# A change to a kernel

A Trainium2 kernel in raw Bass. Each change is traced through the code before it is run; then its result is given, and at the end why.

## The inputs

From the reference program:

~~~python
D_MODEL = 1024
BATCH = 1
SEQ = 1024
DEPTH = 1
DEC_BATCH = 8
DEC_SEQ = 8
PAST_LEN = 8192
PAGE_SIZE = 128
EPS = 1e-6
CONV_W = 4
LRU_WIDTH = D_MODEL
LRU_BLOCKS = 16
LRU_BLOCK = LRU_WIDTH // LRU_BLOCKS
LRU_C = 8.0
GLA_HEADS = 4
GLA_DK = D_MODEL // (2 * GLA_HEADS)
GLA_DV = D_MODEL // GLA_HEADS
GLA_RANK = 16
GLA_TAU = 16.0
GLA_CHUNK = 64
SSD_HEADS = 16
SSD_HEADDIM = D_MODEL // SSD_HEADS
SSD_WIDTH = SSD_HEADS * SSD_HEADDIM
SSD_GROUPS = 2
SSD_STATE = 64
SSD_CHUNK = 64
SSD_CONV_CH = SSD_WIDTH + 2 * SSD_GROUPS * SSD_STATE
MEM_TOKENS = 256
XA_HEADS = 4
XA_HD = D_MODEL // XA_HEADS
D_FF = 256 * (-(-(8 * D_MODEL) // (3 * 256)))
N_BRANCH = 3
IN_SIZES = (LRU_WIDTH, LRU_WIDTH,
            GLA_HEADS * GLA_DK, GLA_HEADS * GLA_DK, GLA_HEADS * GLA_DV, GLA_HEADS * GLA_DV, GLA_RANK,
            SSD_WIDTH, SSD_CONV_CH, SSD_HEADS,
            N_BRANCH * D_MODEL)
N_IN = sum(IN_SIZES)
kernel_name = 'hybrid_lru_gla_ssd_decoder_step'
~~~

The reference program's inputs, by name, type and shape:

~~~text
x_prompt: float32 [1, 1024, 1024]
x_sample: float32 [8, 8, 1024]
mem_prompt: float32 [1, 256, 1024]
state_lru_h: float32 [1, 8, 1024]
state_lru_conv: float32 [1, 8, 3, 1024]
state_gla_S: float32 [1, 8, 4, 128, 256]
state_ssd_h: float32 [1, 8, 16, 64, 64]
state_ssd_conv: float32 [1, 8, 3, 1280]
cache_mem_k: float32 [1, 8, 256, 4, 256]
cache_mem_v: float32 [1, 8, 256, 4, 256]
norm_mix: float32 [1, 1024]
w_in: float32 [1, 1024, 10528]
lru_conv_w: float32 [1, 4, 1024]
lru_conv_b: float32 [1, 1024]
lru_wa: float32 [1, 16, 64, 64]
lru_ba: float32 [1, 1024]
lru_wx: float32 [1, 16, 64, 64]
lru_bx: float32 [1, 1024]
lru_lambda: float32 [1, 1024]
w_lru_out: float32 [1, 1024, 1024]
gla_w_alpha: float32 [1, 16, 512]
gla_b_alpha: float32 [1, 512]
gla_norm: float32 [1, 256]
w_gla_out: float32 [1, 1024, 1024]
ssd_conv_w: float32 [1, 4, 1280]
ssd_conv_b: float32 [1, 1280]
ssd_dt_bias: float32 [1, 16]
ssd_a_log: float32 [1, 16]
ssd_d: float32 [1, 16]
ssd_norm: float32 [1, 1024]
w_ssd_out: float32 [1, 1024, 1024]
w_mix_out: float32 [1, 1024, 1024]
norm_xattn: float32 [1, 1024]
norm_mem: float32 [1, 1024]
w_xq: float32 [1, 1024, 1024]
w_xk: float32 [1, 1024, 1024]
w_xv: float32 [1, 1024, 1024]
w_xo: float32 [1, 1024, 1024]
norm_ffn: float32 [1, 1024]
w_ffn_gate: float32 [1, 1024, 2816]
w_ffn_up: float32 [1, 1024, 2816]
w_ffn_down: float32 [1, 2816, 1024]
norm_final: float32 [1024]
~~~

## The kernel

This version passes the check below. Parts that the changes do not touch are left out, as marked.

~~~python
from contextlib import ExitStack
import concourse.bass as bass
from concourse import mybir
F32 = mybir.dt.float32
F32R = mybir.dt.float32r
ALU = mybir.AluOpType
ACT = mybir.ActivationFunctionType
AX_X = mybir.AxisListType.X
P = 128
D = 1024
DT = D // P
LP = 1024
NB = 8
LS = 8
TS = NB * LS
T = LP + TS
TT = LP // P
# ... lines 18 to 26 left out
XH, XD = 4, 256
# ... lines 28 to 36 left out
R_NMIX, R_NX, R_NFFN, R_NFIN, R_NMEM, R_NSSD, R_GLA, NROW = 40, 41, 42, 43, 44, 45, 46, 47
Q_CONV, Q_CW, Q_CB, QROW = 0, 24, 28, 29
def plan():
    w, jobs = [], ["pk0", "pk1"] + [f"xt{c}" for c in range(TT + 1)]
    def use(tiles, *names):
        jobs.extend(names)
        if len(tiles) == 2 and len(w) % SLOTS == SLOTS - 1:
            tiles = tiles[::-1]
        w.extend((*tile, names[-1]) for tile in tiles)
# ... lines 46 to 49 left out
    for t in range(DT):
        use([("in", C_LX + t * P)], f"lx{t}")
        use([("in", C_LG + t * P)], f"lg{t}")
        jobs.extend([f"lr{t}", f"li{t}"])
    jobs.append("lt")
# ... lines 55 to 57 left out
    for h in range(GH):
        jobs.append(f"ga{h}")
# ... lines 60 to 62 left out
        jobs.append(f"gt{h}")
        for v in range(2):
            use([("in", C_R + h * DV + v * P)], f"gr{h}_{v}")
        jobs.extend(f"go{h}_{c}" for c in range(TT + 1))
    out_jobs(1, "gla_out")
    jobs.append("dtt")
    for t in range(CT):
        use([("in", C_XBC + t * P)], f"sx{t}")
        if t:
            jobs.append(f"st{t - 1}")
    for t in range(DT):
# ... lines 74 to 87 stand in the diff
        if t in (4, 5):
            jobs.append(f"mt{t - 4}")
    for t in range(DT):
        use([("xk", t * P)], f"mk{t}")
        if t == 1:
            jobs.append("xn")
        if t == 6:
            jobs.append("kt0")
    for t in range(DT):
        use([("xv", t * P)], f"mv{t}")
        if t == 1:
            jobs.append("kt1")
        if t == 3:
            jobs.append("vt0")
    jobs.append("vt1")
    for t in range(DT):
        use([("xq", t * P)], f"xq{t}")
    jobs.append("xs0")
    for c in range(TT + 1):
        if c + 1 < TT:
            jobs.append(f"xs{c + 1}")
        if c == TT:
            jobs.append(f"xs{c}")
        jobs.extend([f"xp{c}", f"xv{c}"])
    for t in range(DT):
        use([("xo", t * P)], f"xo{t}")
    jobs.append("fn")
# ... lines 115 to 120 left out
    jobs.extend(f"yt{c}" for c in range(TT + 1))
    return w, jobs
# ... lines 123 to 128 left out
def build(nc, ins, outs, stop=99):
    I, O = ins, outs
    ctx = ExitStack()
    with ctx:
        def sb(name, shape, dt=F32):
            return ctx.enter_context(nc.sbuf_tensor(name, shape, dt))
        def sem(name):
            return ctx.enter_context(nc.semaphore(name))
# ... lines 137 to 140 left out
        HALF = 4 * DT * T
        Hh = at("Hh", [P, DT, T], F32R, 0)
        Hl = at("Hl", [P, DT, T], F32R, HALF)
        Yh = at("Yh", [P, DT, T], F32R, 2 * HALF)
        Yl = at("Yl", [P, DT, T], F32R, 3 * HALF)
# ... lines 146 to 159 left out
        ones = sb("ones", [P, P])
# ... lines 161 to 167 left out
        YT = sb("YT", [P, T // 2])
        rmask = YT[:].bitcast(mybir.dt.bfloat16)
        PV = sb("PV", [P, DT, NROW])
# ... lines 171 to 174 left out
        NSC = sb("NSC", [P, DT])
        LAM = sb("LAM", [P, 4, DT])
        EPSC = sb("EPSC", [P, 1])
        ST = sb("ST", [P, 48])
        def wk(i, n=WT, off=0):
            return WK[:, i * WT + off:i * WT + off + n]
        PS = ctx.enter_context(nc.psum_tensor("PS", [P, 2, 3, 512], F32))
        PM = ctx.enter_context(nc.psum_tensor("PM", [P, 2, 512], F32))
        DTK = wk(7, 288).rearrange("p (s c h) -> p s c h", s=2, c=TT + 1)
        H_ssd = wk(7, 512, 288)
        CBM = wk(7, 256, 800)
        DBC = wk(7, SH, 1056)
        DTB, ALOG = wk(7, SH, 1072), wk(7, SH, 1088)
        DAB = wk(6, 128, D)
# ... lines 189 to 192 left out
        def EC(c):
            return wk(4, 32, D + 48 * (c % 2))
        def WJ(c):
# ... lines 196 to 201 stand in the diff
            if g == 0:
                return Ylf[0:n, :, c * P:c * P + n]
            return wk(6)[0:n, 0:8 * n].rearrange("p (h i) -> p h i", h=8)
# ... lines 205 to 231 left out
        z_scr = nc.dram_tensor("z_scr", ((TT + 1) * P, D), F32, kind="Internal").ap()
# ... lines 233 to 247 left out
        def ready(eng, name):
            n = JOB[name]
            eng.wait_ge(ps_ready[n % 2], n // 2 + 1)
        def read(eng, name):
            n = JOB[name]
            eng.wait_ge(ps_free[n % 2], n // 2 + 1)
        def free_set(eng, name):
            n = JOB[name]
            if n >= 2:
                eng.wait_ge(ps_free[n % 2], n // 2)
        def branch_done(eng, b):
# ... lines 259 to 262 left out
            else:
                eng.wait_ge(S("sy_lo"), 2 * (TT + 1))
        def sum_stored(eng, b, t):
            eng.wait_ge(S(f"m_put{t % 2}"), 16 * (b * DT // 2 + t // 2 + 1))
        def pset(name):
            return PS[:, JOB[name] % 2]
        def done(ins, name):
            ins.then_inc(ps_ready[JOB[name] % 2], 1)
        def freed(ins, name):
            ins.then_inc(ps_free[JOB[name] % 2], 1)
        n_stores = [0]
        sems = {}
        def S(name):
            if name not in sems:
                sems[name] = sem(name)
            return sems[name]
        def seqs(ap):
            return ap[:, LP:T].rearrange("p (b l) -> p b l", b=NB)
        def bc(ap, n):
            return ap.unsqueeze(2).broadcast_to([ap.shape[0], ap.shape[1], n])
        def mid(ap, n):
            return ap.unsqueeze(1).broadcast_to([ap.shape[0], n, ap.shape[1]])
# ... lines 285 to 304 left out
            def link(ins):
                chain[0] += 1
                ins.then_inc(masks, 1)
                pool.wait_ge(masks, chain[0])
# ... lines 309 to 383 left out
        def _(pe):
# ... lines 385 to 409 left out
            def turn(out, in_, n):
                return pe.transpose(out, in_, ident[0:n, 0:n])
# ... lines 412 to 462 left out
            for h in range(GH):
# ... lines 464 to 502 left out
                for c in range(TT + 1):
# ... lines 504 to 506 left out
                    free_set(pe, name)
                    cols = slice(c * P, c * P + n)
                    pe.matmul(pset(name)[0:n, 1, 0:n], KT[:, cols], QT[:, cols], start=True, stop=True)\
                        .then_inc(S("att"), 1)
                    if c < TT:
                        for i in range(2):
# ... lines 513 to 515 left out
                            pe.matmul(PM[:, 0, 0:256] if i == 0 else pset(name)[:, 2, 0:256],
# ... lines 517 to 532 left out
                    else:
# ... lines 534 to 537 left out
                        for b in range(NB):
                            e = h * 24 + 16 + b
                            pe.wait_ge(S("s_upd"), e - 1)
                            pe.matmul(PM[:, 0, 0:256] if b % 2 == 0 else pset(name)[:, 2, 0:256], KEm[:, b, :], V[0:TS, c, :],
# ... lines 542 to 554 left out
            bT, cT = wk(0), wk(1)
            b_tok = wk(2).rearrange("p (c n) -> p c n", c=TT + 1)
            pe.wait_ge(S("dt_in"), 64)
            free_set(pe, "dtt")
            for c in range(TT + 1):
                n = P if c < TT else TS
                mm = turn(pset("dtt")[0:n, 0, c * SH:(c + 1) * SH], wk(6)[0:SH, c * P:c * P + n], SH)
            done(mm, "dtt")
            def turn_tile(name, src):
                free_set(pe, name)
                for c in range(TT + 1):
                    n = P if c < TT else TS
                    mm = turn(pset(name)[0:n, c // 4, (c % 4) * P:(c % 4 + 1) * P], src[:, c * P:c * P + n], P)
                done(mm, name)
            for t in range(CT):
                done(project(f"sx{t}", FIRST_W["in", C_XBC + t * P], Hh, Hl), f"sx{t}")
                if t:
                    pe.wait_ge(S("s_act"), t)
                    turn_tile(f"st{t - 1}", wk(4) if t - 1 < DT else bT)
            for t in range(DT + 1):
# ... lines 575 to 579 left out
                else:
                    free_set(pe, "qt")
                    pe.wait_ge(S("sconv"), CT)
                    for k in range(CT):
                        mm = turn(pset("qt")[0:27, k // 4, (k % 4) * P:(k % 4 + 1) * P], CQ[:, k, :], P)
                    done(mm, "qt")
            def sums(c):
                n = P if c < TT else TS
                cols = slice(c * P, c * P + n)
                le, gt = (m_le, m_gt) if c < TT else (s_le, s_gt)
                da = DTK[0:n, 1, c, :]
                if c == 0:
                    pe.wait_ge(S("s_act"), CT)
                    pe.wait_ge(S("dt_done"), 1)
                    read(pe, f"st{CT - 2}")
# ... lines 595 to 600 stand in the diff
                    pe.matmul(PM[:, 0, 32:48], ones[:], da, start=True, stop=True)
# ... lines 602 to 611 stand in the diff
                name = f"ss{q}"
                pe.wait_ge(S("r"), q + 1)
                free_set(pe, name)
                m = 512 // n
                for i in range(8 // m):
                    mm = pe.matmul(pset(name)[0:n, i, :].rearrange("p (h i) -> p h i", i=n), gt[:],
                                   RM(q)[:, i * m:(i + 1) * m], start=True, stop=True)
                done(mm, name)
            def products(q):
                c, g = divmod(q, 2)
                n = P if c < TT else TS
                cols = slice(c * P, c * P + n)
                name = f"sy{q}"
                pe.wait_ge(S("m"), q + 1)
                pe.wait_ge(S("xdt"), q + 1)
                free_set(pe, name)
                ps = pset(name)
                if c < TT:
                    if q >= 2:
                        read(pe, f"sy{q - 2}")
                    else:
                        pe.wait_ge(S("h_zero"), 1)
                    pe.matmul(ps[0:n, 1, :], cT[64 * g:64 * g + 64, cols], H_ssd[64 * g:64 * g + 64],
                              start=True, stop=True)
                    pe.matmul(ps[64 * g:64 * g + 64, 2, :].rearrange("p (k w) -> p k w", k=4),
                              b_tok[0:n, c, 64 * g:64 * g + 64], XW(q), start=True, stop=True)
                for h in range(8):
                    mm = pe.matmul(ps[0:n, 0, h * HD:(h + 1) * HD], RM(q)[:, h], XDT(q)[:, h // 2, h % 2],
                                   start=True, stop=True)
# ... lines 641 to 661 stand in the diff
                mm = turn(pset("po")[:, 0, k * P:(k + 1) * P], H_ssd[:, k * P:(k + 1) * P], P)
            done(mm, "po")
# ... lines 664 to 669 stand in the diff
                pe.wait_ge(S(f"h_in{b % 2}"), 16 * 2 * (b // 2 + 1))
                free_set(pe, name)
                for k in range(4):
                    mm = turn(pset(name)[:, 0, k * P:(k + 1) * P], wk(0, P, b % 2 * 512 + k * P), P)
                done(mm, name)
            turn_state(0)
            for b in range(NB):
                name = f"ub{b}"
                pe.wait_ge(S("bm"), b + 1)
                free_set(pe, name)
# ... lines 680 to 686 left out
                for g in range(2):
                    mm = pe.matmul(PM[0:TS, g, :], CZ[64 * g:64 * g + 64, b, :],
# ... lines 689 to 691 left out
                read(pe, f"ub{b}")
                free_set(pe, name)
                for k in range(4):
# ... lines 695 to 705 stand in the diff
                return
            def sum_squares(i, k):
                pe.wait_ge(S("nrm_sq"), i * DT + k + 1)
                for c in range(TT + 1):
                    n = P if c < TT else TS
                    mm = pe.matmul(PM[0:n, 0, c:c + 1], wk(4 + k % 2)[:, c * P:c * P + n], ones[:, 0:1],
                                   start=(k == 0 and c == 0), stop=(k == DT - 1), skip_group_check=True)
                mm.then_inc(S("nrm_mm"), 1)
            def spread(i, name):
                pe.wait_ge(S("nrm_rs"), i + 1)
                free_set(pe, name)
                for c in range(TT + 1):
                    n = P if c < TT else TS
                    mm = pe.matmul(pset(name)[:, c // 3, c % 3 * P:c % 3 * P + n],
                                   ST[0:n, c:c + 1].broadcast_to([n, P]), ident[0:n, 0:n], start=True, stop=True)
                done(mm, name)
            def turn_memory(i):
                name = f"mt{i}"
                pe.wait_ge(S("mem_scaled"), 2)
                free_set(pe, name)
                for k in range(DT):
                    mm = turn(pset(name)[:, k // 4, k % 4 * P:(k % 4 + 1) * P], MV[:, i, k * P:(k + 1) * P], P)
                done(mm, name)
            def project_memory(name, w):
                pe.wait_ge(w_split, w + 1)
                free_set(pe, name)
# ... lines 732 to 736 left out
            def turn_kv(name, src, last):
                read(pe, last)
                free_set(pe, name)
                for m in range(2):
                    for t in range(4):
                        mm = turn(pset(name)[:, m, t * P:(t + 1) * P], src[:, t, m * P:(m + 1) * P], P)
# ... lines 743 to 777 left out
            def scores(c):
                name = f"xs{c}"
                free_set(pe, name)
# ... lines 781 to 789 left out
            def turn_probs(c):
# ... lines 791 to 793 left out
                free_set(pe, name)
                for k in range(DT):
                    mm = turn(pset(name)[:, k // 4, k % 4 * P:k % 4 * P + n], Pr(c)[0:n, k * P:(k + 1) * P], n)
                done(mm, name)
            def attend(c):
                name = f"xv{c}"
                read(pe, f"xp{c}")
                free_set(pe, name)
# ... lines 802 to 894 left out
        def _(act):
            chain = [0]
            def link(ins):
                chain[0] += 1
                ins.then_inc(act_chain, 1)
                act.wait_ge(act_chain, chain[0])
# ... lines 901 to 967 left out
            for c in range(TT + 1):
# ... lines 969 to 972 left out
                link(act.activation(wk(5 + c % 2)[0:n, 0:D], wk(3 + c % 2)[0:n, 0:D], ACT.Square,
                                    accum_out=ST[0:n, c:c + 1]))
                act.wait_ge(S("eps"), 1)
                act.activation(ST[0:n, c:c + 1], ST[0:n, c:c + 1], ACT.Sqrt, bias=EPSC[0:n],
                               scale=1.0 / D).then_inc(S("x_std"), 1)
# ... lines 978 to 987 left out
            act.activation(LAM[:, 0], LAM[:, 0], ACT.Exp, scale=-1.0).then_inc(S("lam_exp"), 1)
# ... lines 989 to 991 left out
            for t in range(DT):
# ... lines 993 to 1007 left out
                act.activation(wk(6)[:, 0:T], wk(5)[:, 0:T], ACT.Square).then_inc(S("g_sq"), 1)
                if t == 0:
                    act.wait_ge(S("sc"), 1)
                all_groups(f"lr{t}", wk(2), ACT.Tanh, bias=SC[:, t, 1:2], scale=0.5)
                link(act.activation(wk(3)[:, 0:T], wk(2)[:, 0:T], ACT.Tanh, bias=SC[:, t, 0:1], scale=SC[:, t, 0:1]))
                act.activation(wk(2)[:, 0:T], wk(2)[:, 0:T], ACT.Exp, bias=NSC[:, t:t + 1],
                               scale=NSC[:, t:t + 1]).then_inc(S("a"), 1)
                all_groups(f"li{t}", wk(4), ACT.Tanh, bias=SC[:, t, 2:3], scale=0.5)
                act.wait_ge(S("g_inner"), t + 1)
                act.activation(wk(6)[:, 0:T], wk(6)[:, 0:T], ACT.Tanh, scale=GELU_C).then_inc(S("g_tanh"), 1)
                act.wait_ge(S("u_var"), t + 1)
                act.activation(wk(3)[:, 0:T], wk(3)[:, 0:T], ACT.Sqrt, scale=0.25).then_inc(S("u_mult"), 1)
                act.wait_ge(S("y"), t + 1)
                act.activation(Yh[:, t], wk(5)[:, 0:T], ACT.Copy).then_inc(S("y_hi"), 1)
# ... lines 1022 to 1056 left out
            for h in range(GH):
# ... lines 1058 to 1075 left out
                act.activation(A[3], A[1], ACT.Exp, scale=1.0 / 16).then_inc(S("gl_exp"), 1)
                act.wait_ge(S("gl_d"), h + 1)
                act.activation(A[0], A[0], ACT.Exp, scale=-1.0 / 16).then_inc(S("gl_ed"), 1)
# ... lines 1079 to 1103 left out
                for c in range(TT + 1):
# ... lines 1105 to 1119 left out
                    st = ST[0:n, 24 + q % 2:25 + q % 2]
                    link(act.activation(on(c)[0:n], pset(name)[0:n, 0, 0:DV], ACT.Square, accum_out=st))
                    act.activation(st, st, ACT.Sqrt, bias=EPSC[0:n], scale=1.0 / DV).then_inc(S("g_std"), 1)
# ... lines 1123 to 1126 left out
                for v in range(2):
                    act.activation(Yh[:, 2 * h + v], RS[v], ACT.Copy).then_inc(S("gy_hi"), 1)
            branch_done(act, 1)
            act.dma_start(wk(6)[0:SH, 0:T], dt_scr).then_inc(S("dt_in"), 16)
            act.dma_start(DTB, I["ssd_dt_bias"].broadcast_to([P, SH])).then_inc(S("dt_in"), 16)
            act.dma_start(ALOG, I["ssd_a_log"].broadcast_to([P, SH])).then_inc(S("dt_in"), 16)
            act.dma_start(DBC, I["ssd_d"].broadcast_to([P, SH])).then_inc(S("dt_in"), 16)
# ... lines 1134 to 1141 left out
            act.activation(DT0, DT0, ACT.Exp, scale=-1.0).then_inc(S("dt_exp"), 1)
# ... lines 1143 to 1150 left out
            def copy_turned(name, dst, scale=1.0):
                ready(act, name)
                act.activation(dst[:, 0:8].rearrange("p (a c) n -> p a (c n)", a=2), pset(name)[:, 0:2, :],
                               ACT.Copy, scale=scale)
                freed(act.activation(dst[0:TS, 8], pset(name)[0:TS, 2, 0:P], ACT.Copy, scale=scale), name)
# ... lines 1156 to 1160 left out
            def put_x(t):
                if t < DT:
# ... lines 1163 to 1165 left out
                    copy_turned(f"st{t}", dst, 0.5)
                    put_turned(f"st{t}", dst, x_scr, t, "x_put")
                else:
                    copy_turned(f"st{t}", b_tok)
            for t in range(CT):
# ... lines 1171 to 1182 left out
                act.activation(wk(5)[:, 0:T], wk(4)[:, 0:T], ACT.Tanh, scale=0.5).then_inc(S("s_th"), 1)
            def put_z(t):
# ... lines 1185 to 1188 left out
                put_turned(f"zt{t}", dst, z_scr, t, f"z_put{t % 2}")
            act.wait_ge(S("s_act"), CT)
            act.wait_ge(S("x_put"), 32 * DT)
            for t in range(DT):
# ... lines 1193 to 1196 left out
                for g, (t0, n) in enumerate(GROUPS):
                    ins = act.activation(wk(3 + t % 2)[:, t0:t0 + n], pset(name)[:, g, 0:n], ACT.Tanh, scale=0.5)
# ... lines 1199 to 1203 left out
                tails = [wk(7, 768, 288)[0:27], YT[0:27, 0:512]]
# ... lines 1205 to 1209 left out
                for tail, cols in zip(tails, (slice(0, 768), slice(768, SCC))):
                    store(O["p_ssd_conv"][0, 0, :, cols], tail[0:3])
                    store(O["s_ssd_conv"][0].rearrange("b k f -> (b k) f")[:, cols], tail[3:27])
            put_z(DT - 1)
            for i in range(2):
                act.wait_ge(S(f"z_put{i}"), 32 * 4)
            act.wait_ge(stored, 16 * n_stores[0])
# ... lines 1217 to 1223 stand in the diff
                half = slice(g * 512, (g + 1) * 512)
                act.dma_start(wk(3)[0:n, half], x_scr[c * P:c * P + n, half]).then_inc(S(f"xs_in{g}"), 16)
            def state_in(b):
                src = I["state_ssd_h"][0, b].rearrange("(g k h) p n -> g (h p) k n", g=2, k=4)
                dst = wk(0, 512, b % 2 * 512).rearrange("p (k g n) -> p k g n", k=4, g=2)
                for g in range(2):
                    act.dma_start(dst[:, :, g], src[g]).then_inc(S(f"h_in{b % 2}"), 16)
# ... lines 1231 to 1235 left out
            def exp_sums(c):
                n = P if c < TT else TS
                m = 16 if c < TT else 128
                act.wait_ge(S("sums"), c + 1)
                act.activation(EC(c)[0:n], PM[0:n, 0, 0:32], ACT.Exp)
                act.activation(EL(c), PM[:, 0, 32:32 + m], ACT.Exp).then_inc(S("sc_exp"), 1)
            def exp_decays(q):
                n = P if q < 2 * TT else TS
                name = f"ss{q}"
                m = 512 // n
                ready(act, name)
                for i in range(8 // m):
# ... lines 1248 to 1284 stand in the diff
            n_stores[0] += 2
            state_out(O["p_ssd_h"][0, 0], wk(2, 512), stored)
            SO = [wk(6, 512, 512), wk(4, 512, 512)]
            def copy_state(b):
                name = f"si{b}"
                ready(act, name)
                if b + 2 < NB:
                    state_in(b + 2)
# ... lines 1293 to 1298 left out
            for b in range(NB + 1):
                if b < NB:
                    copy_state(b)
                if b:
                    name = f"uc{b - 1}"
                    ready(act, name)
                    if b >= 3:
                        act.wait_ge(S(f"h_put{(b - 1) % 2}"), 32 * ((b - 1) // 2))
                    freed(act.activation(SO[(b - 1) % 2], pset(name)[:, 0, :], ACT.Copy), name)
                    read(act, name)
                    state_out(O["s_ssd_h"][0, b - 1], SO[(b - 1) % 2], S(f"h_put{(b - 1) % 2}"))
            act.wait_ge(S("si_mm"), NB)
            act.activation(YI[0][0:TS], PM[0:TS, 0, :], ACT.Copy)
            act.activation(YI[1][0:TS], PM[0:TS, 1, :], ACT.Copy).then_inc(S("yi"), 1)
# ... lines 1313 to 1321 stand in the diff
                return
            for t in range(DT - 2, DT):
                sum_stored(act, 2, t)
# ... lines 1325 to 1328 left out
            def load_xt(t):
                cols = slice(t * P, (t + 1) * P)
                act.dma_start(XT[:, t % 2, 0:TT], I["x_prompt"][0, :, cols].rearrange("(c p) f -> p c f", p=P))\
                    .then_inc(S(f"xt_in{t % 2}"), 16)
                act.dma_start(XT[0:TS, t % 2, TT], I["x_sample"].rearrange("b l f -> (b l) f")[:, cols])\
# ... lines 1334 to 1341 left out
            def square(i, k):
                if k >= 2:
                    act.wait_ge(S("nrm_mm"), i * DT + k - 1)
                act.activation(wk(4 + k % 2)[:, 0:T], X[:, k], ACT.Square).then_inc(S("nrm_sq"), 1)
            def roots(i):
                act.wait_ge(S("nrm_mm"), (i + 1) * DT)
                act.activation(ST[:, 0:TT], PM[:, 0, 0:TT], ACT.Sqrt, bias=EPSC[:], scale=1.0 / D)
                act.activation(ST[0:TS, TT:TT + 1], PM[0:TS, 0, TT:TT + 1], ACT.Sqrt, bias=EPSC[0:TS], scale=1.0 / D)\
# ... lines 1350 to 1359 left out
            for t in range(DT):
# ... lines 1361 to 1364 left out
                if t == 1:
                    act.wait_ge(S("mem_in"), 16)
                    for i in range(2):
                        link(act.activation(wk(i)[:, 0:D], MV[:, i], ACT.Square, accum_out=ST[:, 30 + i:31 + i]))
                    act.activation(ST[:, 30:32], ST[:, 30:32], ACT.Sqrt, bias=EPSC[:], scale=1.0 / D)\
# ... lines 1370 to 1411 left out
            def probs(c):
# ... lines 1413 to 1417 left out
                for h in range(XH):
                    ins = act.activation(Pr(c)[0:n, h * M:(h + 1) * M], pset(name)[0:n, h // 2, h % 2 * M:(h % 2 + 1) * M],
                                         ACT.Exp, bias=ST[0:n, 32 + 4 * (c % 2) + h:33 + 4 * (c % 2) + h],
                                         scale=XD ** -0.5,
                                         accum_out=ST[0:n, 40 + 4 * (c % 2) + h:41 + 4 * (c % 2) + h])
# ... lines 1423 to 1492 left out
            for c in range(TT + 1):
# ... lines 1494 to 1498 left out
                freed(act.activation(wk(c % 2)[0:n, 0:D], pset(name)[0:n, 0:2].rearrange("p a c -> p (a c)"), ACT.Copy,
                                     scale=ST[0:n, c:c + 1]), name)
# ... lines 1501 to 1507 left out
        def _(dve):
            chain = [0]
            def link(ins):
                chain[0] += 1
                ins.then_inc(dve_chain, 1)
                dve.wait_ge(dve_chain, chain[0])
            def stt(out, in0, scalar, in1, op0, op1):
                return dve.scalar_tensor_tensor(out=out, in0=in0, scalar=scalar, in1=in1, op0=op0, op1=op1)
            MUL, ADD, SUB = ALU.mult, ALU.add, ALU.subtract
# ... lines 1517 to 1552 left out
            def lo_x(c):
                n = P if c < TT else TS
                dve.wait_ge(S("h_hi"), c + 1)
                dve.tensor_tensor(Hl[:, :, c * P:c * P + n], wk(7)[:, 0:DT * n].rearrange("p (k t) -> p k t", k=DT),
                                  Hh[:, :, c * P:c * P + n].bitcast(F32), SUB).then_inc(S("h_lo"), 1)
# ... lines 1558 to 1593 left out
            dve.tensor_scalar(SC[:, :, 1:3], PV[:, :, R_BA:R_BX + 1], 0.5, None, MUL).then_inc(S("sc"), 1)
# ... lines 1595 to 1599 left out
            for t in range(DT):
# ... lines 1601 to 1609 left out
                stt(TZ, U, 1.0, TZ, ADD, MUL).then_inc(S("u_var"), 1)
# ... lines 1611 to 1623 left out
                stt(G, GP, 0.5, U, MUL, MUL).then_inc(S("y"), 1)
# ... lines 1625 to 1636 left out
            dve.tensor_scalar(LAM[:, 3, 0:GH], PV[:, 0:GH, R_GLA], -1.0, None, MUL).then_inc(S("nb"), 1)
            def chunks(ap, size):
                return ap.rearrange("p (a c) -> p a c", c=size)
            for h in range(GH):
# ... lines 1641 to 1678 left out
                for v in range(2):
                    name = f"gr{h}_{v}"
                    dve.wait_ge(S("gr_th"), 2 * h + v + 1)
                    for g, (t0, n) in enumerate(GROUPS):
                        ins = stt(RS[v][:, t0:t0 + n], RS[v][:, t0:t0 + n], 1.0, pset(name)[:, g, 0:n], ADD, MUL)
                    freed(ins, name)
                    read(dve, name)
                    link(dve.tensor_scalar(RS[v], RS[v], PV[:, 4 + v, R_GLA:R_GLA + 1], 0.5, MUL, MUL))
                read(dve, f"gt{h}")
                dve.tensor_tensor(KEm, mid(KEt[0:TS, 8], NB), bc(seqcol[:], DK), MUL).then_inc(S("kem"), 1)
                def gate_o(c):
# ... lines 1690 to 1693 left out
                    dve.tensor_tensor(r, PM[:, 1, 0:256].rearrange("p (v t) -> p v t", v=2)[:, :, 0:n],
                                      r, MUL).then_inc(S("ymul"), 1)
                def update(e, part, b=None):
# ... lines 1697 to 1699 left out
                    stt(new, old, ST[:, i:i + 1], part, MUL, ADD)\
                        .then_inc(S("s_upd"), 1)
                    dve.wait_ge(S("s_upd"), e + 1)
                for c in range(TT + 1):
# ... lines 1704 to 1709 left out
                    if c < TT:
                        if c:
                            ready(dve, f"go{h}_{c - 1}")
                        update(24 * h + 2 * c, PM[:, 0, 0:256])
                        dve.wait_ge(S("inter"), h * TT + c + 1)
                        update(24 * h + 2 * c + 1, pset(name)[:, 2, 0:256])
                    else:
                        for b in range(NB):
# ... lines 1718 to 1720 left out
                            update(24 * h + 16 + b, PM[:, 0, 0:256] if b % 2 == 0 else pset(name)[:, 2, 0:256], b)
                    dve.wait_ge(S("g_std"), q + 1)
                    st = ST[0:n, 24 + q % 2:25 + q % 2]
                    link(dve.reciprocal(st, st))
                    freed(dve.tensor_scalar(on(c)[0:n], pset(name)[0:n, 0, 0:DV], st, None, MUL), name)
# ... lines 1726 to 1728 left out
                for v in range(2):
                    dve.wait_ge(S("gy_hi"), 2 * h + v + 1)
                    ins = dve.tensor_tensor(Yl[:, 2 * h + v], RS[v], Yh[:, 2 * h + v].bitcast(F32), SUB)
# ... lines 1732 to 1749 left out
            link(stt(dt, tl[2], 2.0, tl[1], MUL, ADD))
# ... lines 1751 to 1760 left out
            for t in range(CT):
                read(dve, f"sx{t}")
                if 1 <= t <= DT:
                    ready(dve, f"st{t - 1}")
# ... lines 1765 to 1769 left out
                ins = stt(wk(4)[:, 0:T], wk(5)[:, 0:T], 1.0, wk(4)[:, 0:T], ADD, MUL)
# ... lines 1771 to 1774 left out
            for t in range(DT):
                name = f"sz{t}"
                dve.wait_ge(S("z_th"), t + 1)
                zt = wk(3 + t % 2)
# ... lines 1779 to 1785 stand in the diff
                return ap.rearrange("p (h d) -> p h d", d=HD)
            def tile_sums(c):
                n = P if c < TT else TS
                le = m_le if c < TT else s_le
# ... lines 1790 to 1796 stand in the diff
                n = P if c < TT else TS
                le = m_le if c < TT else s_le
                dve.tensor_tensor(RM(q), bc(DTK[0:n, 1, c, 8 * g:8 * g + 8], n), mid(le[:], 8), MUL)\
                    .then_inc(S("r"), 1)
            def matrices(q):
                c, g = divmod(q, 2)
                n = P if c < TT else TS
                dve.wait_ge(S("cbm"), c + 1)
                read(dve, f"ss{q}")
                dve.tensor_tensor(RM(q), RM(q), mid(CBM[0:n, g * P:g * P + n], 8), MUL).then_inc(S("m"), 1)
# ... lines 1807 to 1810 left out
            def outputs(q):
                c, g = divmod(q, 2)
                n = P if c < TT else TS
                hs = slice(8 * g, 8 * g + 8)
# ... lines 1815 to 1821 stand in the diff
                if c < TT:
                    kept = mark(dve.tensor_tensor(heads(st), heads(st), bc(EL(c)[64 * g:64 * g + 64, hs], HD), MUL))
                dve.wait_ge(dve_chain, y_state)
                y_sum = mark(dve.tensor_tensor(y, y, ps[0:n, 0, :], ADD))
                if c < TT:
                    dve.wait_ge(dve_chain, kept)
                    freed(dve.tensor_tensor(st, st, ps[64 * g:64 * g + 64, 2, :], ADD), name)
# ... lines 1829 to 1831 left out
                if c < TT:
                    ins.then_inc(S("x_used"), 1)
                    dve.wait_ge(S("x_used"), q + 1)
# ... lines 1835 to 1864 stand in the diff
            ins.then_inc(S("dab"), 1)
            decay_steps(0)
# ... lines 1867 to 1882 stand in the diff
                if b >= 2:
                    ready(dve, f"ub{b - 2}")
                    ready(dve, f"uc{b - 2}")
# ... lines 1886 to 1894 left out
                ready(dve, f"ub{b}")
                freed(dve.tensor_tensor(new, new, pset(f"ub{b}")[:, 0, :], ADD), f"ub{b}")
            q = 2 * TT
# ... lines 1898 to 1912 stand in the diff
                return
            for k in range(DT):
                dve.wait_ge(S("mi_hi"), k + 1)
                dve.tensor_tensor(Hl[:, k], wk(k)[:, 0:T], Hh[:, k].bitcast(F32), SUB).then_inc(S("mi_lo"), 1)
# ... lines 1917 to 1924 left out
            for i in range(2):
# ... lines 1926 to 1929 left out
                for a in range(2):
                    ins = dve.tensor_tensor(wk(7, 512, a * 512).rearrange("p (k m) -> p k m", k=4),
                                            pset(name)[:, a, :].rearrange("p (k m) -> p k m", k=4),
                                            PV[:, 4 * a:4 * a + 4, R_NMEM:R_NMEM + 1].broadcast_to([P, 4, P]), MUL)
# ... lines 1934 to 1938 left out
                dve.tensor_tensor(MNl[:, :, i * P:(i + 1) * P], wk(7, D).rearrange("p (k m) -> p k m", k=DT),
                                  MNh[:, :, i * P:(i + 1) * P].bitcast(F32), SUB).then_inc(S("mem_lo"), 1)
            inverses(0)
            read(dve, "xn")
            for k in range(DT):
# ... lines 1944 to 1946 left out
                link(stt(dst, X[:, k], PV[:, k, R_NX:R_NX + 1], wk(6)[:, 0:T], MUL, MUL))
                link(dve.tensor_copy(Hh[:, k], dst))
                dve.tensor_tensor(Hl[:, k], dst, Hh[:, k].bitcast(F32), SUB).then_inc(S("nrm_lo"), 1)
# ... lines 1950 to 1959 left out
            def probs(c):
                n = P if c < TT else TS
                read(dve, f"xs{c}")
                sums = ST[0:n, 40 + 4 * (c % 2):44 + 4 * (c % 2)]
                link(dve.reciprocal(sums, sums))
                p = Pr(c)[0:n].rearrange("p (h m) -> p h m", h=XH)
                dve.tensor_tensor(p, p, bc(sums, M), MUL).then_inc(S("x_p"), 1)
            def outputs(c):
# ... lines 1968 to 1970 left out
                for a in range(2):
                    cols = slice(c * P, c * P + n)
                    ins = dve.tensor_tensor(Hl[:, 4 * a:4 * a + 4, cols],
                                            pset(name)[:, a, :].rearrange("p (k t) -> p k t", k=4)[:, :, 0:n],
                                            Hh[:, 4 * a:4 * a + 4, cols].bitcast(F32), SUB)
# ... lines 1976 to 2000 left out
            for k in range(DT + 1):
                if k < DT:
                    if k >= 2:
                        dve.wait_ge(S("nrm_lo"), DT + k - 1)
                    stt(wk(4 + k % 2)[:, 0:T], X[:, k], PV[:, k, R_NFFN:R_NFFN + 1], wk(6)[:, 0:T], MUL, MUL)\
# ... lines 2006 to 2010 left out
            def gain(t):
                dve.wait_ge(S("nrm_sq"), 2 * DT + t + 1)
                dve.tensor_scalar(X[:, t], X[:, t], PV[:, t, R_NFIN:R_NFIN + 1], None, MUL).then_inc(S("gained"), 1)
            for c in range(FC + 1):
                for i in range(2 if c < FC else 0):
# ... lines 2016 to 2032 left out
                    dve.tensor_tensor(Fl[:, c % 2, i], h, Fh[:, c % 2, i].bitcast(F32), SUB).then_inc(S("f_lo"), 1)
# ... lines 2034 to 2057 left out
    ins = {name: nc.dram_tensor(f"in_{name}", arrays[f"in_{name}"].shape, F32, kind="ExternalInput").ap()
           for name in _INS}
# ... lines 2060 to 2063 left out
~~~

## The check

Each version is built for the chip and then run in the instruction-level simulator with its race detector on. The run must end, and the outputs must be finite and agree with the reference within bounds. A version can fail by a data race, a semaphore race, a deadlock, NaN or inf, wrong values, a read of memory that it has not written, or a refusal by the build. The simulator fills memory that was never written with NaN and refuses most reads of bytes that still belong to an earlier tile.

## Change 1, to the kernel above

~~~diff
--- before.py
+++ after.py
@@ -74,14 +74,14 @@
         use([("in", C_Z + t * P)], f"sz{t}")
         jobs.append(f"zt{t - 1}" if t else "qt")
     jobs.append(f"zt{DT - 1}")
-    jobs.append("ss0")
+    jobs.extend(["ss0", "ss1"])
     for q in range(2 * TT):
-        jobs.extend([f"sy{q}"] + ([f"ss{q + 1}"] if q + 1 < 2 * TT else []) + [f"sn{q}"])
+        jobs.extend([f"sy{q}"] + ([f"ss{q + 2}"] if q + 2 < 2 * TT else []))
     jobs.extend(["po", "si0"])
     for b in range(NB):
         jobs.extend([f"ub{b}"] + ([f"si{b + 1}"] if b + 1 < NB else []) + [f"uc{b}"])
     q = 2 * TT
-    jobs.extend([f"ss{q}", f"sy{q}", f"ss{q + 1}", f"sn{q}", f"sy{q + 1}", f"sn{q + 1}"])
+    jobs.extend([f"ss{q}", f"ss{q + 1}", f"sy{q}", f"sy{q + 1}"])
     out_jobs(2, "ssd_out")
     for t in range(DT):
         use([("mix", t * P)], f"mx{t}")
@@ -196,6 +196,8 @@
             return wk(4, 16, D + 48 * (c % 2) + 32)
         def EL(c):
             return wk(4, 16, D + 96 + 16 * (c % 2)) if c < TT else wk(3, 128, D)
+        def YZ(q):
+            return wk(4, 512, q % 2 * 512)[0:P if q < 2 * TT else TS]
         def RM(q):
             c, g = divmod(q, 2)
             n = P if c < TT else TS
@@ -595,6 +597,10 @@
                 else:
                     pe.wait_ge(S("sc_exp"), c)
                     pe.wait_ge(S("cbm"), c)
+                def c_dot_b(g):
+                    return pe.matmul(PM[0:n, 0, 160 + g * P:160 + g * P + n], bT[64 * g:64 * g + 64, cols],
+                                     cT[64 * g:64 * g + 64, cols], start=True, stop=True)
+                c_dot_b(0).then_inc(S("cb0"), 1)
                 pe.matmul(PM[0:n, 0, 0:16], le[:], da, start=True, stop=True)
                 pe.matmul(PM[0:n, 0, 16:32], gt[:], da, start=True, stop=True)
                 if c < TT:
@@ -602,10 +608,8 @@
                 else:
                     pe.wait_ge(S("dab"), 1)
                     pe.matmul(PM[:, 0, 32:160], ones[0:n], DAB[0:n], start=True, stop=True)
-                for g in range(2):
-                    mm = pe.matmul(PM[0:n, g, 256:256 + n], bT[64 * g:64 * g + 64, cols], cT[64 * g:64 * g + 64, cols],
-                                   start=True, stop=True)
-                mm.then_inc(S("sums"), 1)
+                pe.wait_ge(S("cb0"), c + 1)
+                c_dot_b(1).then_inc(S("sums"), 1)
             def decays(q):
                 n = P if q < 2 * TT else TS
                 gt = m_gt if q < 2 * TT else s_gt
@@ -641,21 +645,24 @@
                 done(mm, name)
             def turn_y(q):
                 n = P if q < 2 * TT else TS
-                name = f"sn{q}"
                 pe.wait_ge(S("y_norm"), q + 1)
-                free_set(pe, name)
+                if q:
+                    pe.wait_ge(S("sy_lo"), q)
                 for k in range(4):
-                    mm = turn(pset(name)[:, 0, k * P:k * P + n], wk(4)[0:n, 512 + k * P:512 + (k + 1) * P], n)
-                done(mm, name)
+                    mm = turn(PM[:, 1, k * P:k * P + n], YZ(q)[:, k * P:(k + 1) * P], n)
+                mm.then_inc(S("y_turned"), 1)
             sums(0)
             decays(0)
+            decays(1)
             for q in range(2 * TT):
                 if q % 2 == 0:
                     sums(q // 2 + 1)
                 products(q)
-                if q + 1 < 2 * TT:
-                    decays(q + 1)
-                turn_y(q)
+                if q:
+                    turn_y(q - 1)
+                if q + 2 < 2 * TT:
+                    decays(q + 2)
+            turn_y(2 * TT - 1)
             read(pe, f"sy{2 * TT - 1}")
             free_set(pe, "po")
             for k in range(4):
@@ -664,6 +671,7 @@
             pe.wait_ge(S("cz"), 1)
             pe.wait_ge(S("sc_exp"), TT + 1)
             pe.wait_ge(S("cbm"), TT + 1)
+            pe.wait_ge(S("sy_lo"), 2 * TT)
             pe.wait_ge(S("wx2"), 2)
             def turn_state(b):
                 name = f"si{b}"
@@ -695,11 +703,12 @@
                     mm = turn(pset(name)[:, 0, k * P:(k + 1) * P], wk(2, P, b % 2 * 512 + k * P), P)
                 done(mm, name)
             q = 2 * TT
+            pe.wait_ge(S("yi"), 1)
             decays(q)
+            decays(q + 1)
             products(q)
-            decays(q + 1)
+            products(q + 1)
             turn_y(q)
-            products(q + 1)
             turn_y(q + 1)
             out_jobs(2, "ssd_out")
             if stop < 4:
@@ -1217,7 +1226,9 @@
             def load_z(q):
                 c, g = divmod(q, 2)
                 n = P if c < TT else TS
-                act.dma_start(wk(4)[0:n, 0:512], z_scr[c * P:c * P + n, g * 512:(g + 1) * 512]).then_inc(S("z_in"), 16)
+                if q >= 2:
+                    act.wait_ge(S("y_turned"), q - 1)
+                act.dma_start(YZ(q), z_scr[c * P:c * P + n, g * 512:(g + 1) * 512]).then_inc(S(f"z_in{q % 2}"), 16)
             def load_xs(q):
                 c, g = divmod(q, 2)
                 n = P if c < TT else TS
@@ -1248,37 +1259,41 @@
                     ins = act.activation(RM(q)[:, i * m:(i + 1) * m],
                                          pset(name)[0:n, i, :].rearrange("p (h i) -> p h i", i=n), ACT.Exp)
                 freed(ins, name)
-            def square_y(q):
+            def roots_y(q):
                 n = P if q < 2 * TT else TS
                 act.wait_ge(S("y_gated"), q + 1)
                 st = ST[0:n, 28 + q % 2:29 + q % 2]
-                link(act.activation(wk(4)[0:n, 0:512], wk(4)[0:n, 512:1024], ACT.Square, scale=0.5, accum_out=st))
+                link(act.activation(YT[0:n, 0:512], YZ(q), ACT.Square, scale=0.5, accum_out=st))
                 act.activation(st, st, ACT.Sqrt, bias=EPSC[0:n], scale=1.0 / 512).then_inc(S("y_std"), 1)
-                if q + 1 < 2 * (TT + 1):
-                    load_z(q + 1)
             def hi_y(q):
                 c, g = divmod(q, 2)
                 n = P if c < TT else TS
-                read(act, f"sn{q}")
-                act.activation(Yh[:, 4 * g:4 * g + 4, c * P:c * P + n],
-                               YT[:, 0:4 * n].rearrange("p (k t) -> p k t", k=4), ACT.Copy).then_inc(S("sy_hi"), 1)
+                act.wait_ge(S("y_turned"), q + 1)
+                for k in range(4):
+                    ins = act.activation(Yh[:, 4 * g + k, c * P:c * P + n], PM[:, 1, k * P:k * P + n], ACT.Copy,
+                                         scale=PV[:, 4 * g + k, R_NSSD:R_NSSD + 1])
+                ins.then_inc(S("sy_hi"), 1)
             load_z(0)
+            load_z(1)
             load_xs(0)
             load_xs(1)
             exp_sums(0)
             exp_decays(0)
+            exp_decays(1)
             for q in range(2 * TT):
-                if q + 1 < 2 * TT:
-                    exp_decays(q + 1)
+                if q % 2 == 0:
+                    exp_sums(q // 2 + 1)
+                if q:
+                    hi_y(q - 1)
+                    load_z(q + 1)
+                if q + 2 < 2 * TT:
+                    exp_decays(q + 2)
                 act.wait_ge(S("x_used"), q + 1)
                 load_xs(q + 2)
-                square_y(q)
-                if q % 2 == 0:
-                    exp_sums(q // 2 + 1)
-                if q == 2 * TT - 1:
-                    for b in range(2):
-                        state_in(b)
-                hi_y(q)
+                roots_y(q)
+            for b in range(2):
+                state_in(b)
+            hi_y(2 * TT - 1)
             ready(act, "po")
             freed(act.activation(wk(2, 512), pset("po")[:, 0, :], ACT.Copy), "po")
             read(act, "po")
@@ -1313,9 +1328,12 @@
             q = 2 * TT
             exp_decays(q)
             exp_decays(q + 1)
-            square_y(q)
+            for i in range(2):
+                act.wait_ge(S(f"h_put{i}"), 32 * 4)
+            load_z(q + 1)
+            roots_y(q)
+            roots_y(q + 1)
             hi_y(q)
-            square_y(q + 1)
             hi_y(q + 1)
             out_jobs(2)
             if stop < 4:
@@ -1779,7 +1797,7 @@
                 for g, (t0, n) in enumerate(GROUPS):
                     ins = stt(zt[:, t0:t0 + n], zt[:, t0:t0 + n], 1.0, pset(name)[:, g, 0:n], ADD, MUL)
                 freed(ins, name)
-            dve.wait_ge(S("z_in"), 16)
+            dve.wait_ge(S("z_in0"), 16)
             dve.memset(H_ssd, 0.0).then_inc(S("h_zero"), 1)
             dve.wait_ge(S("h_zero"), 1)
             def heads(ap):
@@ -1790,7 +1808,7 @@
                 dve.wait_ge(S("sc_exp"), c + 1)
                 dve.tensor_tensor(WJ(c)[0:n], EC(c)[0:n, 16:32], DTK[0:n, 0, c, :], MUL).then_inc(S("wj"), 1)
                 for g in range(2):
-                    ins = dve.tensor_tensor(CBM[0:n, g * P:g * P + n], PM[0:n, g, 256:256 + n], le[:], MUL)
+                    ins = dve.tensor_tensor(CBM[0:n, g * P:g * P + n], PM[0:n, 0, 160 + g * P:160 + g * P + n], le[:], MUL)
                 ins.then_inc(S("cbm"), 1)
             def decay_steps(q):
                 c, g = divmod(q, 2)
@@ -1815,7 +1833,7 @@
                 name = f"sy{q}"
                 ready(dve, name)
                 ps = pset(name)
-                y = wk(4)[0:n, 512:1024]
+                y = YT[0:n, 0:512]
                 src = ps[0:n, 1, :] if c < TT else YI[g][0:n]
                 y_state = mark(dve.tensor_tensor(heads(y), heads(src), bc(EC(c)[0:n, hs], HD), MUL))
                 st = H_ssd[64 * g:64 * g + 64]
@@ -1835,30 +1853,23 @@
                 else:
                     freed(ins, name)
                     read(dve, name)
-                dve.wait_ge(S("z_in"), 16 * (q + 1))
-                dve.tensor_tensor(y, y, wk(4)[0:n, 0:512], MUL).then_inc(S("y_gated"), 1)
+                dve.wait_ge(S(f"z_in{q % 2}"), 16 * (q // 2 + 1))
+                dve.tensor_tensor(YZ(q), y, YZ(q), MUL).then_inc(S("y_gated"), 1)
             def scale_y(q):
                 n = P if q < 2 * TT else TS
                 dve.wait_ge(S("y_std"), q + 1)
-                y = wk(4)[0:n, 512:1024]
                 sc = ST[0:n, 28 + q % 2:29 + q % 2]
                 link(dve.reciprocal(sc, sc))
-                dve.tensor_scalar(y, y, sc, 0.5, MUL, MUL).then_inc(S("y_norm"), 1)
+                dve.tensor_scalar(YZ(q), YZ(q), sc, 0.5, MUL, MUL).then_inc(S("y_norm"), 1)
             def split_y(q):
                 c, g = divmod(q, 2)
                 n = P if c < TT else TS
-                name = f"sn{q}"
-                ready(dve, name)
-                if q:
-                    dve.wait_ge(S("sy_lo"), q)
-                yt = YT[:, 0:4 * n].rearrange("p (k t) -> p k t", k=4)
-                freed(dve.tensor_tensor(yt, pset(name)[:, 0, :].rearrange("p (k t) -> p k t", k=4)[:, :, 0:n],
-                                        PV[:, 4 * g:4 * g + 4, R_NSSD:R_NSSD + 1].broadcast_to([P, 4, n]), MUL),
-                      name)
                 dve.wait_ge(S("sy_hi"), q + 1)
                 cols = slice(c * P, c * P + n)
-                dve.tensor_tensor(Yl[:, 4 * g:4 * g + 4, cols], yt, Yh[:, 4 * g:4 * g + 4, cols].bitcast(F32),
-                                  SUB).then_inc(S("sy_lo"), 1)
+                for k in range(4 * g, 4 * g + 4):
+                    ins = stt(Yl[:, k, cols], PM[:, 1, k % 4 * P:k % 4 * P + n], PV[:, k, R_NSSD:R_NSSD + 1],
+                              Yh[:, k, cols].bitcast(F32), MUL, SUB)
+                ins.then_inc(S("sy_lo"), 1)
             for b in range(NB):
                 ins = dve.tensor_scalar(DAB[0:TS, b * SH:(b + 1) * SH], DTK[0:TS, 1, TT, :], seqcol[:, b:b + 1],
                                         None, MUL)
@@ -1867,16 +1878,22 @@
             tile_sums(0)
             decay_steps(1)
             matrices(0)
+            matrices(1)
             for q in range(2 * TT):
+                ready(dve, f"sy{q}")
+                if q + 2 < 2 * TT:
+                    decay_steps(q + 2)
+                if q:
+                    dve.wait_ge(S("y_std"), q)
                 outputs(q)
-                if q + 1 < 2 * TT:
-                    matrices(q + 1)
-                scale_y(q)
                 if q % 2 == 0:
                     tile_sums(q // 2 + 1)
                 if q + 2 < 2 * TT:
-                    decay_steps(q + 2)
-                split_y(q)
+                    matrices(q + 2)
+                if q:
+                    split_y(q - 1)
+                scale_y(q)
+            split_y(2 * TT - 1)
             dve.tensor_tensor(CZ, mid(wk(1)[:, LP:T], NB), seqm[:], MUL).then_inc(S("cz"), 1)
             decay_steps(2 * TT)
             for b in range(NB):
@@ -1898,15 +1915,13 @@
             matrices(q)
             dve.wait_ge(S("si_mm"), NB)
             decay_steps(q + 1)
-            for i in range(2):
-                dve.wait_ge(S(f"h_put{i}"), 32 * 4)
+            matrices(q + 1)
             dve.wait_ge(S("yi"), 1)
             outputs(q)
-            matrices(q + 1)
             scale_y(q)
-            split_y(q)
             outputs(q + 1)
             scale_y(q + 1)
+            split_y(q)
             split_y(q + 1)
             out_jobs(2)
             if stop < 4:
~~~

### Trace

1. Hunks in order.
 - `plan`: jobs become `ss0, ss1, sy0, ss2, sy1, ss3, ...`; the `sn` jobs go; the tail is `ss16, ss17, sy16, sy17`.
 - `YZ(q)`: `wk(4)` columns 0:512 or 512:1024 by parity.
 - `sums`: both C·B products move to PM bank 0, columns 160 and 288, with new semaphore `cb0`.
 - `turn_y`: writes PM bank 1, increments `y_turned`, waits `sy_lo`.
 - PE loop and tail: decays two ahead, turns one behind, new waits on `sy_lo` and `yi`.
 - ACT: `load_z` into YZ on `z_in0/1`; `roots_y` squares into YT; `hi_y` reads PM bank 1 with a PV scale; loop and tail reordered, `h_put` waits moved here.
 - DVE: y lives in YT, gating goes into YZ, `split_y` reads PM bank 1; loop and tail reordered.

2. Do job parities and issue order match? Let ss0 be set A. Then ss1 is B, sy0 A, ss2 B, sy1 A, up to sy13 A, ss15 B, sy14 A, sy15 B, po A. The PE issues decays 0, decays 1, products 0, decays 2, products 1, turn 0, decays 3; at q=14 and 15 no decays follow. This is the plan's order, and the tail decays 16, 17, products 16, 17 is as well. `free_set` makes each job wait for the job two earlier, so the counts stay single-valued.

3. Can RM be overwritten early? `decay_steps(q + 2)` for q=1 rewrites `wk(6)`, which `products(1)` reads. It follows `ready(dve, f"sy{q}")`, signalled by the last matmul of products 1, and matmuls finish in program order. For even q, RM lies in the Yl columns of its tile; `split_y(2c)` writes there only after sy of 2c. Closed.

4. YT: may `outputs(q)` overwrite scratch that `roots_y(q-1)` still uses? `if q: dve.wait_ge(S("y_std"), q)` precedes it; in the tail `scale_y(15)` waits `y_std` 16 and `scale_y(16)` waits 17. In the other direction `roots_y` waits `y_gated`. The tails store out of YT ends before `load_z(0)` on ACT, and DVE waits `z_in0` at 16. YT has 544 columns, so 512 fit.

5. YZ: `load_z(2)` waits `y_turned` 1, the end of turn 0, the last reader. `load_z(16)` runs at q=15 with `y_turned` 15, which covers turn 14. `load_z(17)` lands on SO[1] at `wk(4)` 512:1024, after `h_put` 32*4 for both parities. Counts are `16 * (q // 2 + 1)` per parity: q=16 needs 144, the ninth even load. Closed.

6. EC and EL: `exp_sums(c+1)` at q=2c overwrites the copy of tile c-1, read last by `outputs(2c-1)`. ACT ran `roots_y(2c-1)` just before, and it waits `y_gated` 2c, issued after those reads, whose marks were waited on. So that is ordered.

7. Deadlock, middle trip q=4. PE: sums(3) needs `sc_exp` 3 and `cbm` 3 (trip q=2); products(4) needs `m` 5 from matrices(4) in trip 2. DVE goes past sy4, decay_steps(6), `y_std` 4, outputs(4), tile_sums(3) and matrices(6). ACT does exp_sums(3), hi_y(3) on `y_turned` 4; PE turn_y(3) needs `y_norm` 4 and `sy_lo` 3, both from DVE trip 3. Then decays(6) needs `r` 7, already given. split_y(3) gets `sy_hi` 4, scale_y(4) gets `y_std` 5 after `x_used` 5. Everything advances. In the tail PE waits `yi`, which ACT gives after `si_mm`; then ss16, ss17 and products go through. No cycle is seen.

8. PM bank 1: turn_y(q) waits `sy_lo` q, so split_y(q-1), which itself followed `sy_hi`, has read the bank. ACT and DVE reads of one turn are ordered by `sy_hi`. Before `si_mm` writes both banks, PE waits `sy_lo` 16, `sc_exp` 9 and `cbm` 9. After it, `yi` covers ACT's reads. The operands are legal: ACT takes a [P,1] scale, and `stt` has one PSUM input.

9. PM bank 0, prompt tiles (n=128). Order: `c_dot_b(0)` on array rows 0-63, then `le`, `gt`, `ones` with K=128, then `c_dot_b(1)` on rows 64-127. Columns 0:48, 160:288 and 288:416 are disjoint, and `start=True` clears bits, not data. The Trainium skill's page on PSUM says different row tiles may not access the same bank at once and software must synchronise them. The full-height matmuls share rows with both neighbours, and `pe.wait_ge(S("cb0"), c + 1)` orders the two halves. This holds.

10. PM bank 0, sample tile c=8 (issued at q=14), n=64. `da = DTK[0:n, 1, c, :]` has 64 partitions, and `le[:]` is `s_le`, likewise 64 high since its product goes into `RM(q)` of 64 partitions. The third matmul is `pe.matmul(PM[:, 0, 32:160], ones[0:n], DAB[0:n], ...)`, also K=64. All three sit on array rows 0-63 and write bank 0. Next comes `c_dot_b(1)` with `bT[64:128]`, rows 64-127, writing `PM[0:64, 0, 288:352]`, the same bank and quadrants 0 and 1. Which wait separates them? Only `cb0` at 9, incremented by `c_dot_b(0)`, issued before `le`, `gt` and `ones`. It may long be met, because PE first waits on `dab`. Nothing waits for the `ones` matmul, so it and `c_dot_b(1)` are on disjoint row tiles in one bank with no semaphore between them.

11. Does queue order settle step 10? The skill's TensorE page says matmuls start and end in program order, yet on distinct row groups they run concurrently with starts about 4 ns apart. The PSUM page records that two writes from different row tiles of one tiling mode into one bank × quadrant raise a collision or give silently wrong sums. So queue order is not enough. Before the change group 1 went to bank 1 (`PM[0:n, g, 256:256 + n]`), so this pair never shared a bank. The suspicion stands.

12. Remaining: `XDT`, `XW` and `YI` definitions are left out. `matrices(q + 1)` now runs before `outputs(q)`; how many copies XDT has, the unseen lines decide, and the name takes q. Three more semaphore names are net growth; the total cannot be formed.

13. Weighing: slots, counts, YZ, YT and bank 1 are closed by printed waits. The one open access is `c_dot_b(1)` of the sample tile against the preceding 64-row matmuls in PM bank 0, present on every schedule because no wait covers them. The forecast is a race reported as a PSUM bank conflict, with doubt only over whether the detector tells row tiles apart on the PE.

Verdict before the run: it fails with a data race (chance of passing: 35 in 100).

### Result

The version failed with a data race.

~~~text
PsumBankConflict: PSUM bank conflict (core 0): PE WRITE(PM) and the earlier PE WRITE(PM) both use PSUM bank 6, partitions 0-31, and nothing orders them: the earlier instruction is PE instruction #7881 and engine PE is only synchronized with PE instructions through #7879. PSUM collision: two Tensor Engine matmuls from different row tiles (stationary operands at SBUF partitions 0 and 64, tiling mode 64x64) write the same PSUM bank quadrant (partitions 0-63 and 0-63) without ordering. The PE array runs different row tiles of one tiling mode concurrently; on trn2 this is NRT error 1004 (PSUM_COLLISION) at 4 or more fp32 columns per matmul and silently wrong sums at 1-2 columns.
Prior Instruction I-10142 :  PE Matmult out=[dt.float32@PM_set+16:[[1024, 64], [1, 16]]] in=[dt.float32@WK_set+8336:[[9216, 64], [1, 16]], dt.float32@s_gt_set:[[64, 64], [1, 64]]] start_tensor_calc=True stop_tensor_calc=True tile_size=(64, 64) tile_position=(0, 0) 
Current Instruction I-10146 :  PE Matmult wait:S[cb0]>=9 out=[dt.float32@PM_set+288:[[1024, 64], [1, 64]]] in=[dt.float32@WK_set+592000:[[9216, 64], [1, 64]], dt.float32@WK_set+590848:[[9216, 64], [1, 64]]] start_tensor_calc=True stop_tensor_calc=True tile_size=(64, 64) tile_position=(64, 0)  update:S[sums]++1
~~~

## Trying a fix

Step 10 found this: #7881 is its `gt` matmul (`PM+16`, row tile 0), the current instruction its `c_dot_b(1)` (`PM+288`, row tile 64); `cb0` >= 9 covers PE only through #7879. An increment that follows all the low-row writes covers them, so it is put on the `ones` matmul.

~~~diff
--- before.py
+++ after.py
@@ -601,12 +601,13 @@
                     return pe.matmul(PM[0:n, 0, 160 + g * P:160 + g * P + n], bT[64 * g:64 * g + 64, cols],
                                      cT[64 * g:64 * g + 64, cols], start=True, stop=True)
-                c_dot_b(0).then_inc(S("cb0"), 1)
+                c_dot_b(0)
                 pe.matmul(PM[0:n, 0, 0:16], le[:], da, start=True, stop=True)
                 pe.matmul(PM[0:n, 0, 16:32], gt[:], da, start=True, stop=True)
                 if c < TT:
-                    pe.matmul(PM[:, 0, 32:48], ones[:], da, start=True, stop=True)
+                    mm = pe.matmul(PM[:, 0, 32:48], ones[:], da, start=True, stop=True)
                 else:
                     pe.wait_ge(S("dab"), 1)
-                    pe.matmul(PM[:, 0, 32:160], ones[0:n], DAB[0:n], start=True, stop=True)
+                    mm = pe.matmul(PM[:, 0, 32:160], ones[0:n], DAB[0:n], start=True, stop=True)
+                mm.then_inc(S("cb0"), 1)
                 pe.wait_ge(S("cb0"), c + 1)
                 c_dot_b(1).then_inc(S("sums"), 1)
~~~

Matmuls complete in program order, so `cb0` at `c + 1` now also covers `c_dot_b(0)`, `le` and `gt`, for prompt and sample tiles alike. Each call still gives one increment, so the counts hold and no semaphore is added. The earlier four share array rows and need no wait among themselves. The remaining risk is a fault hidden behind this one, in the left-out `XDT` and `XW` lines or the reordered tail; the printed waits there look complete. Chance of passing: 82 in 100.

The patched version passed the check.

The run confirms that the reordered increment passes with the reordered loops around it; the patched version was not run on a chip. The patch cures the fault: the wait now covers every low-row write of the call. It gives up any overlap of `c_dot_b(1)` with them, and on prompt tiles it orders more than the fault needed. A second increment and wait in the `else` branch alone would also do.

## Why change 1 failed

The rule that decides the case is the one on the Trainium skill's PSUM page: matmuls from different row tiles of one tiling mode may not write one bank quadrant unordered; and, as the message shows, a semaphore wait covers only what was issued up to its increment. Before the change, `PM[0:n, g, 256:256 + n]` gave group 1's product its own bank.

On a chip the page gives error 1004 at 4 or more columns, and here there are 16 and 64. Whether this pair overlaps with the `ones` matmul between them is not run.

The trace in hindsight. The forecast was right, by the right cause. Steps 10 and 11 decided it.

Step 10 names as the unordered partner "the `ones` matmul"; the message names the `gt` one, which step 13 includes under "preceding 64-row matmuls". The message speaks of row tiles of one tiling mode, here 64x64. The `ones` matmul writes all 128 partitions, so its mode may differ, and neither run shows that it is a partner too. Step 10 is false in "because PE first waits on `dab`": DVE raises `dab` once, before `decay_steps(0)`, so at q=14 it holds nothing back. `cb0` may be met simply because three matmuls stand between the one that raises it and the wait.

The result settles step 13's doubt: the detector does tell row tiles apart. Step 10's height of `s_le` was inferred; the message prints `s_gt` at 64x64. Step 12 rested on left-out lines; the patched version leaves them alone and passes.

To carry over. When matmuls of one tiling mode whose operands start at different partitions are moved into one PSUM bank and write the same quadrant of it, check for each tile height that a wait or an explicit drain between them covers the last such matmul on the other row tile, not only an earlier one.
